# A change to a kernel

A Trainium2 kernel in raw Bass. Each change is traced through the code before it is run; then its result is given, and at the end why.

## The inputs

From the reference program:

~~~python
D_MODEL = 1024
BATCH = 1
SEQ = 1024
DEPTH = 2
GRID_W = 64
CTX_LEN = 256
HEAD_DIM = 64
BRANCH_W = D_MODEL // 2
MIX_W = 2 * BRANCH_W
NA_HEADS = BRANCH_W // HEAD_DIM
NA_WIN_ROWS = 8
NA_WIN_COLS = 16
GQA_HEADS = BRANCH_W // HEAD_DIM
GQA_KV_HEADS = 2
GQA_GROUP = GQA_HEADS // GQA_KV_HEADS
GQA_KV_W = GQA_KV_HEADS * HEAD_DIM
ROPE_THETA = 10000.0
ROPE_FREQS = HEAD_DIM // 4
Q_BLOCK = 128
RWKV_HEADS = BRANCH_W // HEAD_DIM
DECAY_LORA = 32
ICLR_LORA = 32
HY_WIDTH = BRANCH_W
HY_ORDER = 2
HY_POS_BANDS = 16
HY_POS_DIM = 1 + 2 * HY_POS_BANDS
HY_FILTER_HIDDEN = 64
HY_DECAY_TARGET = 1e-2
HY_FAST_DECAY_PCT = 0.3
HY_SLOW_DECAY_PCT = 1.5
NORM_EPS = 1e-6
RWKV_GN_EPS = 64e-5
N_ATTN_LAYERS = (DEPTH + 1) // 2
N_REC_LAYERS = DEPTH // 2
ATTN_SPLITS = (BRANCH_W, BRANCH_W, BRANCH_W, BRANCH_W, BRANCH_W, GQA_KV_W, GQA_KV_W, BRANCH_W)
ATTN_IN = 6 * BRANCH_W + 2 * GQA_KV_W
RWKV_SHIFT_W = 3 * BRANCH_W + 2 * DECAY_LORA + 2 * ICLR_LORA
DEPTH_2 = 1
CHUNK = 128
def setup_inputs(seed=0):
    out = dict(first_inputs(seed))
    for name, value in second_inputs(seed + 1).items():
        if name != "x":
            out[name + "_2"] = value
    return out
def setup_inputs(seed=0):
    import zlib
    import numpy as np
    out = dict(_drawn_inputs(seed))
    spreads = {}
    factors = {'gqa_q_gain': 6.051,
     'gqa_k_gain': 5.809,
     'rwkv_w_up': 3.58,
     'rwkv_gn_w': 4.69,
     'rwkv_gn_b': 3.771}
    for name, (base, spread) in spreads.items():
        noise = np.random.default_rng([zlib.crc32(name.encode()), seed]).standard_normal(out[name].shape)
        drawn = base * np.exp(spread * noise) if base else spread * noise
        out[name] = jnp.asarray(drawn.astype(out[name].dtype))
    for name, factor in factors.items():
        out[name] = (out[name] * factor).astype(out[name].dtype)
    return out
~~~

## The kernel

This version passes the check below. Parts that the changes do not touch are left out, as marked.

~~~python
from contextlib import ExitStack
import numpy as np
import concourse.bass as bass
from concourse import mybir
F32 = mybir.dt.float32
F32R = mybir.dt.float32r
ACT = mybir.ActivationFunctionType
ALU = mybir.AluOpType
AX = mybir.AxisListType
P = 128
D = 1024
KT = D // P
LAT = 1024
CTX = 256
# ... lines 15 to 17 left out
HD = 64
# ... lines 19 to 27 left out
        self.eng, self.sem, self.n = eng, sem, 0
# ... lines 29 to 32 left out
def high(eng, to, src):
    return eng.tensor_copy(to, src)
def low(eng, to, src, hi):
    return eng.tensor_tensor(to, src, hi.bitcast(F32), ALU.subtract)
class Stage:
# ... lines 38 to 43 left out
    def ps(self, name, shape=(P, 512), dt=F32):
        return self.stack.enter_context(self.nc.psum_tensor(f"{self.name}_{name}", list(shape), dt))
    def sem(self, name):
        s = self.stack.enter_context(self.nc.semaphore(f"{self.name}_{name}"))
        self.sems.append(s)
        return s
# ... lines 50 to 59 left out
def front_stage(nc, ap, ident, gains, mods, x, ctx, xT, table):
    RING = 4
    NT = LT + CT
    slots = {1: [0], 2: [1, 2], 3: [3], 4: [4, 5], 5: [6], 6: [7, 8], 7: [9]}
    pad, PADD, REP, table_in, table_out = table
    with Stage(nc, "front") as st:
# ... lines 66 to 89 left out
        with nc.Block() as block:
            @block.sync
            def _(sp):
                sp.dma_start(ident[:, :], ap["ident"]).then_inc(small_in, 16)
                at = 0
# ... lines 95 to 254 left out
        to = bass.ds(i * 2 * P + p * P, P)
# ... lines 256 to 263 left out
def norm_stage(nc, name, ident, tiles, xT, x_of, y_of=None, gate=None, y_row=None, z_row=None, z_out=None,
               modA=None, modB=None):
    lo, hi = tiles
    with Stage(nc, name) as st:
# ... lines 268 to 276 left out
        loaded = [st.sem(f"loaded{p}") for p in range(2)]
# ... lines 278 to 280 left out
        split = st.sem("split")
# ... lines 282 to 296 left out
        with nc.Fori(lo, hi) as i:
            with nc.Block() as block:
# ... lines 299 to 311 left out
                def _(act):
                    for n, (p, what) in enumerate(rms_of):
                        src = y[p] if what == "y" else x[p]
                        act.wait_ge(loaded[p], nload)
                        act.wait_ge(z_ready, n + 1)
                        nc.scalar.activation(sq[:, :], src[:, :], ACT.Square, accum_out=ss[:, n:n + 1]).then_inc(ss_ready, 1)
                        act.wait_ge(ms_ready, n + 1)
                        nc.scalar.activation(rs[:, n:n + 1], ss[:, n:n + 1], ACT.Sqrt).then_inc(rt_ready, 1)
                        if what == "n":
                            for b in range(2):
                                act.wait_ge(trans, 2 * p + b + 1)
                                for k in range(4 * b, 4 * b + 4, 1):
                                    nc.scalar.activation(
                                        xf[:, p, k, :], pt[2 * p + b][:, (k % 4) * P:(k % 4 + 1) * P],
                                        ACT.Identity, scale=modA[:, k:k + 1],
                                        bias=(modB[:, k:k + 1] if modB is not None else 0.0)).then_inc(evac, 1)
# ... lines 328 to 374 left out
def gemm_stage(nc, name, xT, kt, mt, w_of, nb, wn, out_of):
    R = 4 if mt % 4 == 0 else 5
# ... lines 377 to 379 left out
    with Stage(nc, name) as st:
# ... lines 381 to 386 left out
        summed = [st.sem(f"summed{r}") for r in range(R)]
        emptied = [st.sem(f"emptied{r}") for r in range(R)]
        stored = [st.sem(f"stored{r}") for r in range(R)]
        with nc.Block() as block:
# ... lines 391 to 411 left out
            def _(pe):
                for r in range(R):
                    pe.sem_inc(emptied[r], 1)
                with pe.Fori(0, nb) as j:
                    for b in range(2):
                        for m in range(mt):
# ... lines 418 to 425 left out
                            mm.then_inc(summed[r], 1)
            def evacuate(eng, j, b, m):
                r = m % R
                eng.wait_ge(summed[r], (j * 2 + b) * per + m // R + 1)
                eng.wait_ge(stored[r], (j * 2 + b) * per * 16 + m // R * 16 + 16)
            def program(eng, odd, evac, split):
                split(0, 0)
                def block_of(j, b, following):
                    mine = [m for m in range(mt) if m % 2 == odd]
                    for n, m in enumerate(mine):
                        evacuate(eng, j, b, m)
# ... lines 437 to 439 left out
                if nb > 1:
                    with eng.Fori(0, nb - 1) as j:
# ... lines 442 to 446 left out
            def _(act):
                def split(j, b):
                    act.wait_ge(w_in, (j * 2 + b) * 16 + 16)
                    for g in range(G):
                        ks = slice(g * kg, (g + 1) * kg)
                        nc.scalar.copy(wh[b][:, ks, :], w[:, ks, :]).then_inc(high_out, 1)
                def evac(j, b, m):
                    nc.scalar.copy(o[m % R][:, :], acc[m % R][:, 0:wn]).then_inc(emptied[m % R], 1)
                program(act, 1, evac, split)
            @block.vector
            def _(dve):
                def split(j, b):
                    for g in range(G):
                        ks = slice(g * kg, (g + 1) * kg)
                        dve.wait_ge(high_out, (j * 2 + b) * G + g + 1)
                        low(dve, wl[b][:, ks, :], w[:, ks, :], wh[b][:, ks, :]).then_inc(low_out, 1)
# ... lines 463 to 465 left out
def attn_prep_stage(nc, ap, ident, U, QT, pairs, rope_rows, row0):
    NH = 10
    lo, hi = pairs
    with Stage(nc, f"prep{lo}") as st:
# ... lines 470 to 478 left out
        pt = [st.ps(f"pt{i}") for i in range(8)]
        loaded = [st.sem(f"loaded{p}") for p in range(2)]
# ... lines 481 to 495 left out
        with nc.Fori(lo, hi) as i:
            with nc.Block() as block:
# ... lines 498 to 538 left out
                def _(dve):
                    link = Linked(dve, dve_seq)
                    for p in range(2):
                        dve.wait_ge(ss_ready, p + 1)
                        link(dve.tensor_reduce(ss[:, p, :], sq[:, :, :], AX.X, ALU.add))
# ... lines 544 to 555 left out
                        dve.wait_ge(dve_seq, link.n)
                        link(dve.tensor_tensor(xn[p][:, :, :], xn[p][:, :, :], cs[p][:, 0:1, :].to_broadcast([P, NH, HD]), ALU.mult))
                        dve.tensor_tensor(xn[p][:, :, :], xn[p][:, :, :], tmp[:, :, :], ALU.add).then_inc(roped, 1)
                        dve.wait_ge(roped, p + 1)
                    for p in range(2):
                        dve.wait_ge(trans, 4 + 2 * p + 1)
                        dve.tensor_copy(tb[:, 8:12, p * P:(p + 1) * P], pt[4 * p + 2][:, :].rearrange("p (b t) -> p b t", t=P)).then_inc(evac_v, 1)
# ... lines 563 to 573 stand in the diff
    kvs = sorted(set(kv_of))
    lead = [kv_of.index(g) for g in kvs]
    with Stage(nc, name) as st:
        q_raw = [st.sb(f"q_raw{i}", [P, NQ]) for i in range(2)]
        k_raw = [st.sb(f"k_raw{i}", [P, nk]) for i in range(2)]
        v = [st.sb(f"v{i}", [P, nk // P, HD]) for i in range(2)]
        if split:
            q_two = [st.sb(f"q_two{i}", [P, NQ], F32R) for i in range(2)]
            k_high = [st.sb(f"k_high{i}", [P, nk], F32R) for i in range(2)]
            k_low = [st.sb(f"k_low{i}", [P, nk], F32R) for i in range(2)]
        prob = [st.sb(f"prob{i}", [P, SMAX]) for i in range(2)]
        probT = [st.sb(f"probT{i}", [P, NT, P]) for i in range(2)]
        mx = st.sb("mx", [P, 2])
# ... lines 587 to 595 stand in the diff
            mask = st.sb("mask", [P, 5, 640])
            biased = [st.sb(f"biased{i}", [P, SMAX]) for i in range(2)]
        if causal is not None:
# ... lines 599 to 605 stand in the diff
        scored, maxed, probs, trans, turned, summed, normed, dve_seq, bias_ready = (st.sem(n) for n in (
            "scored", "maxed", "probs", "trans", "turned", "summed", "normed", "dve_seq", "bias_ready"))
# ... lines 608 to 614 stand in the diff
            groups.append([list(range(g, min(g + 4, len(tl)))) for g in range(0, len(tl), 4)])
        first = [0]
        for g in groups:
# ... lines 618 to 623 stand in the diff
            return kvs.index(kv_of[h])
        def scores_done(eng, w):
            eng.wait_ge(maxed if has_bias(w) else probs, w + 1)
        with nc.Block() as block:
            @block.sync
            def _(sp):
                def load(h):
                    g = kv(h)
                    if split:
                        if h >= 2:
                            sp.wait_ge(q_high_out, h - 1)
                            sp.wait_ge(q_low_out, h - 1)
                    else:
                        if h >= 2:
                            sp.wait_ge(scored, (h - 1) * NU)
                        else:
                            sp.wait_ge(zeroed, 4)
                    for r in range(2 if split else 1):
# ... lines 642 to 654 stand in the diff
                        for r in range(2):
                            sp.dma_start(table[h % 2][HD * r:HD * (r + 1), :].rearrange("p (j k) -> p j k", k=HD), table_in(h, r)).then_inc(table_loaded[h % 2], 16)
                load(0)
                if window is not None:
                    sp.dma_start(mask[:, :, :], window.rearrange("c p k -> p c k")).then_inc(const_in, 16)
                elif causal is not None:
                    sp.dma_start(mask[:, :], causal).then_inc(const_in, 16)
                load(1)
                for h in range(heads):
                    if h + 2 < heads:
                        load(h + 2)
                    if h % 2:
                        sp.wait_ge(normed, (h + 1) * NU)
# ... lines 668 to 696 stand in the diff
                        if h >= 2:
                            pool.wait_ge(maxed, (h - 1) * NU)
                        for c, off in enumerate((8, 6, 4, 2, 0)):
# ... lines 700 to 772 stand in the diff
                        act.wait_ge(summed, w - 1)
                    for i, tl in enumerate(groups[w]):
                        n = first[w] + i
# ... lines 776 to 789 stand in the diff
            def _(dve):
                link = Linked(dve, dve_seq)
                if not split:
                    for t in q_raw + k_raw:
                        dve.memset(t[:, :], 0.0).then_inc(zeroed, 1)
                if causal is not None:
# ... lines 796 to 807 stand in the diff
                        link(dve.tensor_copy(to[:, 0:CTX], src[:, 0:CTX]))
# ... lines 809 to 815 stand in the diff
                    link(dve.reciprocal(rden[:, w % 2:w % 2 + 1], den[:, w % 2:w % 2 + 1]))
# ... lines 817 to 823 stand in the diff
                    if w >= LA:
                        normalize(w - LA)
            st.clear()
PADR = 19
def na_stage(nc, ap, ident, U, QT, REP, O):
    start = [min(max(i - 2, 0), 3) for i in range(LT)]
    kind = [{8: 0, 6: 1, 4: 2, 2: 3, 0: 4}[2 * s - 2 * i + 8] for i, s in enumerate(start)]
    units = [dict(q=i * P, keys=[(LAT, CTX), (s * P, 640)], tiles=[8, 9] + [s + a for a in range(5)], bias=k)
             for i, (s, k) in enumerate(zip(start, kind))]
    units += [dict(q=LAT + i * P, keys=[(LAT, CTX)], tiles=[8, 9], bias=None) for i in range(CT)]
    qv = QT[0:HW, :].rearrange("(h d) t -> h d t", d=HD)
    kv = QT[HW:2 * HW, :].rearrange("(h d) t -> h d t", d=HD)
    vv = U[:, 1024:1536].rearrange("(m p) (h d) -> h p m d", p=P, d=HD)
    ov = O[:, 0:HW].rearrange("(x p) (j s d) -> j p x s d", p=P, s=2, d=HD)
    def table_in(h, r):
# ... lines 839 to 845 stand in the diff
    qv = QT[2 * HW:3 * HW, :].rearrange("(h d) t -> h d t", d=HD)
    kv = QT[3 * HW:3 * HW + 2 * HD, :].rearrange("(g d) t -> g d t", d=HD)
# ... lines 848 to 854 stand in the diff
    inv = (np.float32(10000.0) ** (-np.arange(16, dtype=np.float32) / np.float32(16))).astype(np.float32)
    ang = (pos[:, :, None] * inv).astype(np.float32)
    c, s = np.cos(ang), np.sin(ang)
    out = np.zeros((TOK, 2, 2, 2, 16), np.float32)
    out[:, 0] = 1.0
    out[:LAT, 0] = c[:, :, None, :]
    out[:LAT, 1, :, 0], out[:LAT, 1, :, 1] = -s, s
    return out.reshape(TOK, 2, HD)
def window_mask():
    out = np.full((5, P, 640), -1e30, np.float32)
    for k, i in enumerate((0, 1, 3, 6, 7)):
        s = min(max(i - 2, 0), 3)
        for p in range(P):
            qr, qc = 2 * i + p // 64, p % 64
            r0, c0 = min(max(qr - 4, 0), 8), min(max(qc - 8, 0), 48)
            for r in range(10):
                if r0 <= 2 * s + r < r0 + 8:
                    out[k, p, 64 * r + c0:64 * r + c0 + 16] = 0.0
# ... lines 873 to 877 left out
C = 64
# ... lines 879 to 894 left out
def rwkv_feature_stage(nc, ap, ident, U2, FE, segments):
    place = [(row0 + i * P, out0 + i * P) for tiles, row0, out0 in segments for i in range(tiles)]
    NT = len(place)
    with Stage(nc, "feat") as st:
# ... lines 899 to 911 left out
        pz = [st.ps(f"pz{b}", (P, 4 * HW)) for b in range(2)]
        names = ("const_in", "zeroed", "summed", "shifted", "tanh", "trans", "turned", "lora_mm", "gates", "kk_raw", "sq_out", "ms_ready",
                 "rt_ready", "kk_ready", "done_v", "done_a", "done_p", "stored", "dve_seq")
        (const_in, zeroed, summed, shifted, tanh, trans, turned, lora_mm, gates, kk_raw, sq_out, ms_ready,
         rt_ready, kk_ready, done_v, done_a, done_p, stored, dve_seq) = (st.sem(n) for n in names)
        loaded = [st.sem(f"loaded{b}") for b in range(2)]
# ... lines 918 to 921 left out
        with nc.Block() as block:
            @block.sync
            def _(sp):
                def load(n):
                    if n >= 2:
                        sp.wait_ge(shifted, n - 1)
                        sp.wait_ge(summed, n - 1)
# ... lines 929 to 953 left out
            def _(pool):
                def add(n):
# ... lines 956 to 960 left out
                    pool.tensor_tensor(s[b][:, :], u[b][0][:, :], u[b][2][:, :], ALU.add).then_inc(summed, 1)
# ... lines 962 to 972 left out
            def _(act):
                def begin(n):
# ... lines 975 to 979 left out
                    nc.scalar.copy(lora[:, 1, :, 0:32], s[b][:, 1600:1664].rearrange("p (j r) -> p j r", r=32)).then_inc(tanh, 1)
                    if n >= 2:
                        act.wait_ge(stored, 16 * (n - 1))
                    nc.scalar.copy(field(n, 0), split(s[b][:, 0:512]))
# ... lines 984 to 987 left out
                    nc.scalar.copy(loraT[:, :, :], pz[b][:, 0:2 * P].rearrange("p (a t) -> p a t", a=2)).then_inc(turned, 1)
# ... lines 989 to 1027 left out
            def _(dve):
# ... lines 1029 to 1034 left out
                def begin(n):
                    b = n % 2
                    dve.wait_ge(summed, n + 1)
# ... lines 1038 to 1066 left out
def rwkv_scan_stage(nc, ap, ident, FE, Y):
    NP2 = HEADS // 2
    LEV = 6
    with Stage(nc, "scan") as st:
        tri = st.sb("tri", [P, 4, P])
        masks = st.sb("masks", [P, 16, C])
        one = st.sb("one", [P, 1])
        S = [[st.sb(f"S{d}{c}", [P, NP2, C]) for c in range(2)] for d in range(2)]
# ... lines 1075 to 1087 left out
        X = [st.sb(f"X{d}", [P, LEV, NP2, P]) for d in range(2)]
# ... lines 1089 to 1101 left out
        HALF = [slice(0, C), slice(C, P)]
        def at(d, n):
# ... lines 1104 to 1108 left out
        def mixed(eng, d, n):
            if emits(n):
                eng.wait_ge(e[d]["ys_mm"], n - CCH + 1)
            else:
                eng.wait_ge(e[d]["s_mm"], n + 1)
# ... lines 1114 to 1127 left out
        with nc.Block() as block:
            @block.sync
            def _(sp):
                sp.dma_start(tri[:, :, :], ap["tri"]).then_inc(const_in, 16)
                sp.dma_start(masks[:, :, :], ap["scan_masks"]).then_inc(const_in, 16)
                def load(n):
                    for d in range(2):
# ... lines 1135 to 1137 left out
                        for b in range(2):
                            sp.dma_start(F[d][n % 3][HALF[b], 0:3, :, :], FEv[at(d, n)][:, b, 0:3 * 256]).then_inc(e[d][f"loaded{n % 3}_"], 16)
                            sp.dma_start(F[d][n % 3][HALF[b], 3:6, :, :], FEv[at(d, n)][:, b, (3 + 3 * d) * 256:(6 + 3 * d) * 256]).then_inc(e[d][f"loaded{n % 3}_"], 16)
# ... lines 1141 to 1143 left out
                for n in range(NCH):
                    if n + 3 < NCH:
                        load(n + 3)
                    if emits(n):
                        for d in range(2):
                            sp.wait_ge(e[d]["y_out"], n - CCH + 1)
                            for b in range(2):
                                sp.dma_start(Yv[d][at(d, n) - CCH, b], Yo[d][n % 2][HALF[b], :, :]).then_inc(e[d][f"stored{n % 2}_"], 16)
# ... lines 1152 to 1155 left out
            def _(pe):
# ... lines 1157 to 1168 left out
                def turn(n, x):
                    to = (2, 1, 0, 1)[x]
                    for d in range(2):
# ... lines 1172 to 1179 left out
                        src = qa[d][:, x // 2, :, :] if x % 2 == 0 else qk[d][n % 2][:, 1 - x // 2, :, :]
# ... lines 1181 to 1250 left out
                pieces = {(1, 1): ((0, 0), (0, 1)), (2, 0): ((0, 2),), (3, 0): ((0, 3),), (4, 0): ((1, 0),), (4, 1): ((1, 1), (1, 2)), (5, 0): ((1, 3),)}
# ... lines 1252 to 1521 left out
    for before in (True, False):
# ... lines 1523 to 1530 left out
def hyena_conv3_stage(nc, ap, U2, HX):
    W3 = 3 * HW
    with Stage(nc, "conv3") as st:
# ... lines 1534 to 1537 left out
        loaded = [st.sem(f"loaded{p}") for p in range(2)]
# ... lines 1539 to 1547 left out
        with nc.Fori(0, LT // 2) as i:
            with nc.Block() as block:
                @block.sync
                def _(sp):
                    for p in range(2):
                        for a in range(3):
                            src = rows(U2[LAT0 + a - 1:LAT0 + a - 1 + LAT, HY0:HY0 + W3], True)
# ... lines 1555 to 1576 left out
def hyena_stage(nc, ap, HX, O):
    with Stage(nc, "hy") as st:
# ... lines 1579 to 1583 left out
        with Stage(nc, "hyp") as sr:
# ... lines 1585 to 1593 left out
            work = (zs, t0, t1, od)
# ... lines 1595 to 1799 left out
def hyena_convolve(nc, ap, HX, z, KS, Y, rk, Fm, f_in, work, O):
    zs, od = work[0], work[3]
    order = [(q, e) for e in range(2) for q in range(4)]
    with Stage(nc, "inv") as st:
# ... lines 1804 to 1808 left out
        skip_in, x_in, summed, z_out, y_out, z_mm, copied, taken, y_ready, stored, seq = (st.sem(n) for n in (
            "skip_in", "x_in", "summed", "z_out", "y_out", "z_mm", "copied", "taken", "y_ready", "stored", "seq"))
        g_in = [st.sem(f"g_in{i}") for i in range(LT)]
        with nc.Block() as block:
            @block.sync
            def _(sp):
# ... lines 1815 to 1826 left out
                ov = O[0:LAT, HW:D].rearrange("(q p e) d -> q e p d", p=P, e=2)
                for i, (q, e) in enumerate(order):
                    sp.wait_ge(y_out, i + 1)
                    sp.dma_start(ov[q, e], z[:, q, e, :]).then_inc(stored, 16)
                sp.wait_ge(stored, 16 * LT)
            @block.tensor
            def _(pe):
                def inverse(o):
                    for js in ((0, 1, 2), (3,)):
                        for i, (q, e) in enumerate(order):
# ... lines 1837 to 1845 left out
                            if js[-1] == 3:
                                mm.then_inc(summed, 1)
# ... lines 1848 to 1862 left out
            def _(act):
                for n in range(8):
# ... lines 1865 to 1867 left out
                    nc.scalar.copy(od[n % 2][:, :], bank[2 * (n % 4) + 1][:, :]).then_inc(copied, 1)
            @block.vector
            def _(dve):
# ... lines 1871 to 1879 left out
                def finish(o, out):
                    for i, (q, e) in enumerate(order):
                        dve.wait_ge(summed, LT * o + i + 1)
# ... lines 1883 to 1887 left out
                for j in range(4):
# ... lines 1889 to 1892 left out
                    if j == 0:
                        dve.wait_ge(summed, LT)
# ... lines 1895 to 1898 left out
def hyena_constants():
# ... lines 1900 to 1908 left out
    window = np.exp(-t[:, None] * np.abs(deltas)).astype(f)[place]
# ... lines 1910 to 1922 left out
def rwkv_readout_stage(nc, ap, FE, Y, O):
    GN_EPS = 64e-5
    with Stage(nc, "read") as st:
# ... lines 1926 to 1932 left out
        loaded = [st.sem(f"loaded{p}") for p in range(2)]
# ... lines 1934 to 1942 left out
        with nc.Fori(0, LT // 2) as i:
            with nc.Block() as block:
# ... lines 1945 to 1964 left out
                def heads(x):
# ... lines 1966 to 1977 left out
                def _(dve):
                    link = Linked(dve, seq)
                    for p in range(2):
# ... lines 1981 to 1983 left out
                        link(dve.tensor_reduce(m[p][:, 0, :], heads(yy), AX.X, ALU.add))
                        link(dve.tensor_scalar(m[p][:, 0, :], m[p][:, 0, :], 1.0 / HD, None, ALU.mult))
                        dve.tensor_tensor(heads(yy), heads(yy), m[p][:, 0, :].unsqueeze(2).to_broadcast([P, HEADS, HD]), ALU.subtract).then_inc(centred, 1)
                        dve.wait_ge(pseq, 4 * p + 4)
                        link(dve.tensor_reduce(m[p][:, 2, :], heads(f[p][:, 2, :]), AX.X, ALU.add))
                        link(dve.tensor_tensor(heads(f[p][:, 1, :]), heads(f[p][:, 1, :]), m[p][:, 2, :].unsqueeze(2).to_broadcast([P, HEADS, HD]), ALU.mult))
                        dve.wait_ge(squared, p + 1)
                        link(dve.tensor_reduce(m[p][:, 1, :], heads(sq[p][:, :]), AX.X, ALU.add))
# ... lines 1992 to 1994 left out
                        link(dve.tensor_tensor(heads(yy), heads(yy), m[p][:, 1, :].unsqueeze(2).to_broadcast([P, HEADS, HD]), ALU.mult))
# ... lines 1996 to 1999 left out
def forget_stage(nc, ap, U3, keep):
    with Stage(nc, "forget") as st:
# ... lines 2002 to 2006 left out
        pc = st.ps("pc")
        loaded, x_ready, exped, lns, lf, mm_done, seq = (st.sem(n) for n in ("loaded", "x_ready", "exped", "lns", "lf", "mm_done", "seq"))
        with nc.Block() as block:
# ... lines 2010 to 2015 left out
            def _(act):
                act.wait_ge(x_ready, 1)
                nc.scalar.activation(g[:, :, :], g[:, :, :], ACT.Exp).then_inc(exped, 1)
                act.wait_ge(exped, 1)
                nc.scalar.activation(g[:, :, :], g[:, :, :], ACT.Ln, bias=1.0).then_inc(lns, 1)
# ... lines 2021 to 2043 left out
def fox_prep_stage(nc, ident, U3, csum, QF):
    with Stage(nc, "foxp") as st:
# ... lines 2046 to 2048 left out
        pt = [st.ps(f"pt{i}") for i in range(8)]
        loaded = [st.sem(f"loaded{p}") for p in range(2)]
# ... lines 2051 to 2053 left out
        with nc.Fori(0, LT // 2) as i:
            with nc.Block() as block:
# ... lines 2056 to 2080 left out
                def _(act):
                    for p in range(2):
                        for g in (0, 2):
                            act.wait_ge(trans, 4 * p + g + 1)
                            nc.scalar.copy(tb[:, 4 * g:4 * g + 4, p * P:(p + 1) * P], pt[4 * p + g][0:KF, :].rearrange("p (b t) -> p b t", t=P)).then_inc(evac_a, 1)
# ... lines 2086 to 2089 left out
                        for g in range(4):
                            for n in range(4):
                                mm = pe.transpose(pt[4 * p + g][0:KF, n * P:(n + 1) * P], aug[p][:, 4 * g + n, :], ident[:, :])
                            mm.then_inc(trans, 1)
            st.clear()
def fox_stage(nc, ap, ident, U3, QF, O):
    units = [dict(q=i * P, keys=[(0, P * (i + 1))], tiles=list(range(i + 1)), bias=None) for i in range(LT)]
# ... lines 2097 to 2103 stand in the diff
        u = [st.sb(f"u{p}", [P, D]) for p in range(2)]
        t = [st.sb(f"t{p}", [P, HW]) for p in range(2)]
        sq = [st.sb(f"sq{p}", [P, HW]) for p in range(2)]
        m = [st.sb(f"m{p}", [P, 2]) for p in range(2)]
        gb = st.sb("gb", [P, 2, HW])
        ws = st.sb("ws", [P, HEADS, P])
        wsT = st.sb("wsT", [P, HEADS, P])
# ... lines 2111 to 2113 left out
        pt = [st.ps(f"pt{i}") for i in range(3)]
        pm = [st.ps(f"pm{i}") for i in range(2)]
        const_in, trans, gelu, centred, squared, ms_ready, rt_ready, v_ready, mixed, done, stored, seq = (st.sem(n) for n in (
            "const_in", "trans", "gelu", "centred", "squared", "ms_ready", "rt_ready", "v_ready", "mixed", "done", "stored", "seq"))
        loaded = [st.sem(f"loaded{p}") for p in range(2)]
# ... lines 2119 to 2140 left out
        with nc.Fori(0, LT // 2) as i:
            with nc.Block() as block:
# ... lines 2143 to 2169 left out
                def _(dve):
                    link = Linked(dve, seq)
                    for p in range(2):
                        v = u[p][:, HW:D]
                        dve.wait_ge(gelu, p + 1)
                        link(dve.tensor_reduce(m[p][:, 0:1], v, AX.X, ALU.add))
# ... lines 2176 to 2192 left out
def project_stage(nc, name, ident, nt, xT, o_of, w_dram, x_of, mod_of, gates_of=None, o_gain=None, gate_of=None,
                  y_row=None, z_row=None, z_out=None):
    with Stage(nc, name) as st:
# ... lines 2196 to 2206 left out
        pt = [st.ps(f"pt{b}") for b in range(2)]
        acc = [st.ps(f"acc{b}", (P, D)) for b in range(2)]
        pn = [st.ps(f"pn{b}") for b in range(2)]
# ... lines 2210 to 2212 left out
        (row_in, w_high, w_low, silu, gated, turned, o_high_a, o_high_v, o_low, summed, emptied, z_ready, ss_ready,
         ms_ready, rt_ready, xn_ready, flipped, evac, split, zz, stored, seq, o_ss, o_ms, o_rt, o_evac) = (st.sem(n) for n in (
            "row_in", "w_high", "w_low", "silu", "gated", "turned", "o_high_a", "o_high_v", "o_low", "summed", "emptied", "z_ready",
# ... lines 2216 to 2224 left out
        with nc.Block() as block:
# ... lines 2226 to 2268 left out
            def _(pe):
# ... lines 2270 to 2277 left out
                def product(m):
# ... lines 2279 to 2294 left out
                    mm.then_inc(summed, 1)
# ... lines 2296 to 2312 left out
            def _(act):
# ... lines 2314 to 2324 left out
                def o_evacuate(m):
                    if gates_of:
                        act.wait_ge(turned, 2 * m + 1)
                        nc.scalar.copy(xT[0][:, 0:4, tile(m)], four(pt[0])).then_inc(o_high_a, 1)
# ... lines 2329 to 2337 left out
                def square(m, r):
                    first_z = 1 if y_row is not None else 0
                    if r < first_z:
                        act.wait_ge(summed, m + 1)
# ... lines 2342 to 2360 left out
                def evacuate(m):
                    scale, bias = mod_of(m)
# ... lines 2363 to 2370 left out
                for k in range(KT):
                    act.wait_ge(w_in[k % 2], 16 * (k // 2 + 1))
                    nc.scalar.copy(wh[:, k, :], raw[k % 2][:, :]).then_inc(w_high, 1)
# ... lines 2374 to 2490 left out
def ffn_in_stage(nc, ap, xT, hT):
    turns = FF // P // 2
    wv = ap["w_ffn_in_2"][0].rearrange("(k p) (u j b n) -> j b u p k n", p=P, u=2, b=2, n=P)
    with Stage(nc, "ffi") as st:
# ... lines 2495 to 2499 left out
        w_in, high_out, low_out, summed = ([st.sem(f"{n}{u}") for u in range(2)] for n in ("w_in", "high_out", "low_out", "summed"))
        silu, done = st.sem("silu"), st.sem("done")
        def tiles(eng, tile):
# ... lines 2503 to 2569 left out
def ffn_out_stage(nc, w, hT, out):
    kt = FF // P
    wv = w.rearrange("(k p) (h n) -> h k p n", p=P, n=512)
    ov = out.rearrange("(m p) (h n) -> h m p n", p=P, n=512)
    with Stage(nc, "g8") as st:
# ... lines 2575 to 2582 left out
        h_high, h_low, w_high, w_low, step_done, summed, emptied_a, emptied_v, stored = (st.sem(n) for n in (
# ... lines 2584 to 2660 left out
def gemm(nc, name, xT, kt, mt, w, out, n0, n, wn, row_of=lambda m: m * P):
    assert n % (2 * wn) == 0
    wv = w[:, n0:n0 + n].rearrange("(k p) (j b n) -> j b p k n", p=P, b=2, n=wn)
    ov = out[:, n0:n0 + n].rearrange("r (j b n) -> j b r n", b=2, n=wn)
# ... lines 2665 to 2668 left out
def build(nc, ap, out, scratch, part="ab"):
    U1 = scratch("U1", (TOK, ATTN_IN))
    QT = scratch("QT", (13 * P, TOK))
    PADD = scratch("PADD", (HEADS, PADR, P))
    REP = scratch("REP", (HD, HEADS, PADR, P))
# ... lines 2674 to 2690 left out
    with Stage(nc, "main") as st:
        ident = st.sb("ident", [P, P])
        gains = st.sb("gains", [P, 3, KT])
        mods = {"rec": mod_tiles(st, "rec")}
        with Stage(nc, "la") as s0:
            mods["attn"] = mod_tiles(s0, "attn")
            A, B, G = mods["attn"]
            with Stage(nc, "l1") as s1:
                xT = [s1.sb(n, [P, KT, TOK], F32R) for n in ("x_high", "x_low")]
                pad = s1.sb("pad", [HEADS, PADR, P])
                table_in, table_out = s1.sem("table_in"), s1.sem("table_out")
# ... lines 2702 to 2752 left out
def constants():
    tri, scan_masks = scan_constants()
    feats, window, dft, idft, alt = hyena_constants()
    s, t = np.meshgrid(np.arange(P), np.arange(P), indexing="ij")
    return dict(ident=np.eye(P, dtype=np.float32), rope=rope_table(), window_mask=window_mask(), tri=tri, scan_masks=scan_masks,
                hy_feats=feats, hy_window=window, dft=dft, idft=idft, alternate=alt,
                tri128=(s <= t).astype(np.float32),
                causal_mask=np.where(s >= t, 0.0, -1e30).astype(np.float32))
# ... lines 2761 to 2772 left out
    data = {name: np.ascontiguousarray(inputs[name]) for name in _INS}
# ... lines 2774 to 2781 left out
~~~

## The check

Each version is built for the chip and then run in the instruction-level simulator with its race detector on. The run must end, and the outputs must be finite and agree with the reference within bounds. A version can fail by a data race, a semaphore race, a deadlock, NaN or inf, wrong values, a read of memory that it has not written, or a refusal by the build. The simulator fills memory that was never written with NaN and refuses most reads of bytes that still belong to an earlier tile.

## Change 1, to the kernel above

~~~diff
--- before.py
+++ after.py
@@ -563,11 +563,12 @@
                         dve.wait_ge(trans, 4 + 2 * p + 2)
                         dve.tensor_copy(tb[:, 12, p * P:(p + 1) * P], pt[4 * p + 3][:, 0:P]).then_inc(evac_v, 1)
             st.clear()
-def attention_stage(nc, name, ident, K, nk, units, heads, kv_of, q_in, k_in, v_in, o_out, LA, split, table_in=None, window=None, causal=None):
+def attention_stage(nc, name, ident, K, nk, units, heads, kv_of, q_in, k_in, v_in, o_out, LA, shared, split, table_in=None, window=None, causal=None):
     SMAX = max(sum(n for _, n in u["keys"]) for u in units)
     NB = (SMAX + 511) // 512
-    NS = LA
-    NPT = 8 - NB * NS - 2
+    NPT = 2
+    HALF = 512 * NB - 256 if shared else 512 * NB
+    NPO = 1 if shared else 2
     NQ = max(u["q"] for u in units) + P
     NT = (SMAX + P - 1) // P
     NU = len(units)
@@ -587,9 +588,10 @@
         den = st.sb("den", [P, 2])
         rden = st.sb("rden", [P, 2])
         o = [st.sb(f"o{i}", [P, NU, 2, HD]) for i in range(2)]
-        scores = [st.ps(f"scores{i}", [P, 512 * NB]) for i in range(NS)]
+        both = st.ps("scores", [P, 2 * HALF])
+        scores = [both[:, i * HALF:(i + 1) * HALF] for i in range(2)]
         pt = [st.ps(f"pt{i}") for i in range(NPT)]
-        po = [st.ps(f"po{i}") for i in range(2)]
+        po = [st.ps(f"po{i}") for i in range(NPO)]
         if window is not None:
             table = [st.sb(f"table{i}", [P, 18 * HD]) for i in range(2)]
             bias = [st.sb(f"bias{i}", [P, 5, 640]) for i in range(2)]
@@ -599,7 +601,8 @@
             mask = st.sb("mask", [P, P])
         const_in, zeroed = st.sem("const_in"), st.sem("zeroed")
         loaded = [st.sem(f"loaded{i}") for i in range(2)]
-        kv_loaded = [st.sem(f"kv_loaded{i}") for i in range(2)]
+        k_loaded = [st.sem(f"k_loaded{i}") for i in range(2)]
+        v_loaded = [st.sem(f"v_loaded{i}") for i in range(2)]
         table_loaded = [st.sem(f"table_loaded{i}") for i in range(2)]
         stored = [st.sem(f"stored{i}") for i in range(2)]
         q_high_out, q_low_out, k_high_out, k_low_out = (st.sem(n) for n in ("q_high_out", "q_low_out", "k_high_out", "k_low_out"))
@@ -608,7 +611,6 @@
         work = [(h, x) for h in range(heads) for x in range(NU)]
         N = len(work)
         QN = 32 if split else 16
-        KN = 48 if split else 32
         groups = []
         for h, x in work:
             tl = units[x]["tiles"]
@@ -618,6 +620,17 @@
             first.append(first[-1] + len(g))
         def width(w):
             return sum(n for _, n in units[work[w][1]]["keys"])
+        def at0(w):
+            return 256 if shared and w % 2 and width(w) < HALF else 0
+        def parts(w):
+            out, at = [], at0(w)
+            for c0, n in units[work[w][1]]["keys"]:
+                while n:
+                    m = min(n, 512 - (at + w % 2 * HALF) % 512)
+                    out.append((at, c0, m))
+                    at, c0, n = at + m, c0 + m, n - m
+            mine = [p for p in out if shared and (p[0] + w % 2 * HALF) // 512 == NB - 1]
+            return [p for p in out if p not in mine], mine
         def has_bias(w):
             return window is not None and units[work[w][1]]["bias"] is not None
         def kv(h):
@@ -642,13 +655,16 @@
                         sp.dma_start(q_raw[h % 2][r * HD:r * HD + K, :], q_in(h)).then_inc(loaded[h % 2], 16)
                     if lead[g] == h:
                         if g >= 2:
-                            sp.wait_ge(summed, lead[g - 1] * NU)
                             if split:
                                 sp.wait_ge(k_high_out, g - 1)
                                 sp.wait_ge(k_low_out, g - 1)
+                            else:
+                                sp.wait_ge(scored, lead[g - 1] * NU)
                         for r in range(2 if split else 1):
-                            sp.dma_start(k_raw[g % 2][r * HD:r * HD + K, :], k_in(kv_of[h])).then_inc(kv_loaded[g % 2], 16)
-                        sp.dma_start(v[g % 2][:, :, :], v_in(kv_of[h])).then_inc(kv_loaded[g % 2], 16)
+                            sp.dma_start(k_raw[g % 2][r * HD:r * HD + K, :], k_in(kv_of[h])).then_inc(k_loaded[g % 2], 16)
+                        if g >= 2:
+                            sp.wait_ge(summed, lead[g - 1] * NU)
+                        sp.dma_start(v[g % 2][:, :, :], v_in(kv_of[h])).then_inc(v_loaded[g % 2], 16)
                     if window is not None:
                         if h >= 2:
                             sp.wait_ge(bias_ready, 5 * (h - 1))
@@ -668,29 +684,30 @@
                         sp.dma_start(o_out(h // 2), o[h // 2 % 2][:, :, :, :]).then_inc(stored[h // 2 % 2], 16)
                 for i in range(2):
                     sp.wait_ge(stored[i], 16 * (heads // 4))
-            def halves(eng, h):
-                g = kv(h)
-                eng.wait_ge(loaded[h % 2], QN * (h // 2 + 1))
-                if h >= 2:
-                    eng.wait_ge(scored, (h - 1) * NU)
-                return g
             @block.gpsimd
             def _(pool):
                 for h in range(heads if split else 0):
-                    g = halves(pool, h)
+                    g = kv(h)
                     if h:
-                        pool.wait_ge(k_low_out, kv(h - 1) + 1)
+                        pool.wait_ge(q_low_out, h)
                         if window is not None:
                             pool.wait_ge(bias_ready, 5 * h)
+                    if lead[g] == h:
+                        pool.wait_ge(k_loaded[g % 2], QN * (g // 2 + 1))
+                        if g >= 2:
+                            pool.wait_ge(scored, lead[g - 1] * NU)
+                        high(pool, k_high[g % 2][:, :], k_raw[g % 2][:, :]).then_inc(k_high_out, 1)
+                        pool.wait_ge(k_high_out, g + 1)
+                        low(pool, k_low[g % 2][:, :], k_raw[g % 2][:, :], k_high[g % 2][:, :]).then_inc(k_low_out, 1)
+                    pool.wait_ge(k_low_out, g + 1)
+                    pool.wait_ge(loaded[h % 2], QN * (h // 2 + 1))
+                    if h >= 2:
+                        pool.wait_ge(scored, (h - 1) * NU)
+                    high(pool, q_two[h % 2][:, :], q_raw[h % 2][:, :]).then_inc(q_high_out, 1)
                     pool.wait_ge(q_high_out, h + 1)
                     low(pool, q_two[h % 2][HD:P, :], q_raw[h % 2][HD:P, :], q_two[h % 2][HD:P, :]).then_inc(q_low_out, 1)
-                    pool.wait_ge(q_low_out, h + 1)
-                    if lead[g] == h:
-                        pool.wait_ge(k_high_out, g + 1)
-                        if g >= 2:
-                            pool.wait_ge(scored, lead[g - 1] * NU)
-                        low(pool, k_low[g % 2][:, :], k_raw[g % 2][:, :], k_high[g % 2][:, :]).then_inc(k_low_out, 1)
                     if window is not None:
+                        pool.wait_ge(q_low_out, h + 1)
                         if h == 0:
                             pool.wait_ge(const_in, 16)
                         pool.wait_ge(table_loaded[h % 2], 32 * (h // 2 + 1))
@@ -700,73 +717,88 @@
                             pool.tensor_tensor(bias[h % 2][:, c, :], table[h % 2][:, off * HD:off * HD + 640], mask[:, c, :], ALU.add).then_inc(bias_ready, 1)
             @block.tensor
             def _(pe):
-                def score(w):
+                def score(w, late=0):
                     h, x = work[w]
-                    u, g, at = units[x], kv(h), 0
-                    if x == 0:
+                    u, g = units[x], kv(h)
+                    if x == 0 and not late:
                         if split:
                             pe.wait_ge(q_low_out, h + 1)
                             pe.wait_ge(k_low_out, g + 1)
                         else:
                             pe.wait_ge(loaded[h % 2], QN * (h // 2 + 1))
-                        pe.wait_ge(kv_loaded[g % 2], KN * (g // 2 + 1))
-                    if w >= NS:
-                        scores_done(pe, w - NS)
-                    pieces = []
-                    for c0, n in u["keys"]:
-                        while n:
-                            m = min(n, 512 - at % 512)
-                            pieces.append((at, c0, m))
-                            at, c0, n = at + m, c0 + m, n - m
+                            pe.wait_ge(k_loaded[g % 2], QN * (g // 2 + 1))
+                    if shared and late:
+                        if w:
+                            scores_done(pe, w - 1)
+                    elif w >= 2:
+                        scores_done(pe, w - 2)
+                    pieces = parts(w)[late]
                     qs = slice(u["q"], u["q"] + P)
                     for at, c0, m in pieces:
-                        to = scores[w % NS][:, at:at + m]
+                        to = scores[w % 2][:, at:at + m]
                         if split:
                             pe.matmul(to, q_two[h % 2][:, qs], k_high[g % 2][:, c0:c0 + m], start=True, stop=False)
                             mm = pe.matmul(to, q_two[h % 2][:, qs], k_low[g % 2][:, c0:c0 + m], start=False, stop=True)
                         else:
                             mm = pe.matmul(to, q_raw[h % 2][:, qs], k_raw[g % 2][:, c0:c0 + m], start=True, stop=True)
-                    mm.then_inc(scored, 1)
-                def mix(w):
-                    h, x = work[w]
-                    u, g = units[x], kv(h)
-                    pe.wait_ge(probs, w + 1)
+                    if late or not parts(w)[1]:
+                        mm.then_inc(scored, 1)
+                def turning(w, some):
+                    if 0 in some:
+                        pe.wait_ge(probs, w + 1)
                     for i, tl in enumerate(groups[w]):
                         n = first[w] + i
+                        if i not in some:
+                            continue
                         if n >= NPT:
                             pe.wait_ge(turned, n - NPT + 1)
                         for a, t in enumerate(tl):
                             mm = pe.transpose(pt[n % NPT][:, a * P:(a + 1) * P], prob[w % 2][:, t * P:(t + 1) * P], ident[:, :])
                         mm.then_inc(trans, 1)
-                    if w >= 2:
-                        pe.wait_ge(normed, w - 1)
+                def mix(w):
+                    h, x = work[w]
+                    u, g = units[x], kv(h)
+                    if x == 0:
+                        pe.wait_ge(v_loaded[g % 2], 16 * (g // 2 + 1))
+                    if w >= NPO:
+                        pe.wait_ge(normed, w - NPO + 1)
                     for i, tl in enumerate(groups[w]):
                         pe.wait_ge(turned, first[w] + i + 1)
                         for t in tl:
-                            mm = pe.matmul(po[w % 2][:, 0:HD], probT[w % 2][:, t, :], v[g % 2][:, u["tiles"][t], :],
+                            mm = pe.matmul(po[w % NPO][:, 0:HD], probT[w % 2][:, t, :], v[g % 2][:, u["tiles"][t], :],
                                            start=(t == 0), stop=(t == len(u["tiles"]) - 1))
                     mm.then_inc(summed, 1)
-                for w in range(N + LA):
-                    if w < N:
-                        score(w)
-                    if w >= LA:
-                        mix(w - LA)
+                if shared:
+                    score(0)
+                    score(1)
+                    if parts(0)[1]:
+                        score(0, 1)
+                    for w in range(1, N + 1):
+                        if w < N and parts(w)[1]:
+                            score(w, 1)
+                        turning(w - 1, (0, 1))
+                        if w + 1 < N:
+                            score(w + 1)
+                        turning(w - 1, (2,))
+                        mix(w - 1)
+                else:
+                    for w in range(N + LA):
+                        if w >= LA:
+                            turning(w - LA, (0, 1))
+                        if w < N:
+                            score(w)
+                        if w >= LA:
+                            mix(w - LA)
             @block.scalar
             def _(act):
-                def halve(h):
-                    g = halves(act, h)
-                    nc.scalar.copy(q_two[h % 2][:, :], q_raw[h % 2][:, :]).then_inc(q_high_out, 1)
-                    if lead[g] == h:
-                        act.wait_ge(kv_loaded[g % 2], KN * (g // 2 + 1))
-                        nc.scalar.copy(k_high[g % 2][:, :], k_raw[g % 2][:, :]).then_inc(k_high_out, 1)
                 def softmax(w):
-                    n = width(w)
+                    n, a = width(w), at0(w)
                     act.wait_ge(maxed, w + 1)
                     if w >= 2:
                         act.wait_ge(trans, first[w - 1])
                         act.wait_ge(normed, w - 1)
-                    src = biased[w % 2] if has_bias(w) else scores[w % NS]
-                    nc.scalar.activation(prob[w % 2][:, 0:n], src[:, 0:n], ACT.Exp, bias=mx[:, w % 2:w % 2 + 1],
+                    src = biased[w % 2] if has_bias(w) else scores[w % 2]
+                    nc.scalar.activation(prob[w % 2][:, 0:n], src[:, a:a + n], ACT.Exp, bias=mx[:, w % 2:w % 2 + 1],
                                          accum_out=den[:, w % 2:w % 2 + 1]).then_inc(probs, 1)
                 def turn(w):
                     if w >= 2:
@@ -776,14 +808,9 @@
                         act.wait_ge(trans, n + 1)
                         nc.scalar.copy(probT[w % 2][:, tl[0]:tl[-1] + 1, :],
                                        pt[n % NPT][:, 0:len(tl) * P].rearrange("p (b t) -> p b t", t=P)).then_inc(turned, 1)
-                if split:
-                    halve(0)
-                    halve(1)
                 for w in range(N + LA):
                     if w >= LA:
                         turn(w - LA)
-                        if split and work[w - LA][1] == 0 and 2 <= work[w - LA][0] + 1 < heads:
-                            halve(work[w - LA][0] + 1)
                     if 0 <= w - LA + 1 < N:
                         softmax(w - LA + 1)
             @block.vector
@@ -796,12 +823,12 @@
                     dve.wait_ge(const_in, 16)
                 def maximum(w):
                     h, x = work[w]
-                    u, n, src = units[x], width(w), scores[w % NS]
+                    u, n, a, src = units[x], width(w), at0(w), scores[w % 2]
                     dve.wait_ge(scored, w + 1)
                     if w >= 2:
                         dve.wait_ge(probs, w - 1)
                     if has_bias(w):
-                        dve.wait_ge(bias_ready, 5 * (h + 1))
+                        dve.wait_ge(bias_ready, 5 * h + u["bias"] + 1)
                         to = biased[w % 2]
                         dve.tensor_tensor(to[:, CTX:CTX + 640], src[:, CTX:CTX + 640], bias[h % 2][:, u["bias"], :], ALU.add).then_inc(dve_seq, 1)
                         link.n += 1
@@ -809,7 +836,7 @@
                         src = to
                     if causal is not None:
                         link(dve.tensor_tensor(src[:, n - P:n], src[:, n - P:n], mask[:, :], ALU.add))
-                    dve.tensor_reduce(mx[:, w % 2:w % 2 + 1], src[:, 0:n], AX.X, ALU.max, negate=True).then_inc(maxed, 1)
+                    dve.tensor_reduce(mx[:, w % 2:w % 2 + 1], src[:, a:a + n], AX.X, ALU.max, negate=True).then_inc(maxed, 1)
                 def normalize(w):
                     h, x = work[w]
                     dve.wait_ge(probs, w + 1)
@@ -817,7 +844,7 @@
                     dve.wait_ge(summed, w + 1)
                     if x == 0 and h % 2 == 0 and h >= 4:
                         dve.wait_ge(stored[h // 2 % 2], 16 * (h // 4))
-                    dve.tensor_scalar(o[h // 2 % 2][:, x, h % 2, :], po[w % 2][:, 0:HD], rden[:, w % 2:w % 2 + 1], None, ALU.mult).then_inc(normed, 1)
+                    dve.tensor_scalar(o[h // 2 % 2][:, x, h % 2, :], po[w % NPO][:, 0:HD], rden[:, w % 2:w % 2 + 1], None, ALU.mult).then_inc(normed, 1)
                 for w in range(N + LA):
                     if w < N:
                         maximum(w)
@@ -839,7 +866,7 @@
         return bass.AP(tensor=REP.tensor, offset=(1 - r) * P + HD - 1 + h * PADR * P,
                        ap=[[HEADS * PADR * P - 1, HD], [P, 18], [1, HD]])
     attention_stage(nc, "na", ident, HD, TOK, units, HEADS, list(range(HEADS)), lambda h: qv[h], lambda g: kv[g], lambda g: vv[g], lambda j: ov[j],
-                    2, True, table_in=table_in, window=ap["window_mask"])
+                    2, False, True, table_in=table_in, window=ap["window_mask"])
 def gqa_stage(nc, ap, ident, U, QT, O):
     units = [dict(q=i * P, keys=[(0, TOK)], tiles=list(range(10)), bias=None) for i in range(LT)]
     units += [dict(q=LAT + i * P, keys=[(LAT, CTX)], tiles=[8, 9], bias=None) for i in range(CT)]
@@ -848,7 +875,7 @@
     vv = U[:, 2688:2816].rearrange("(m p) (g d) -> g p m d", p=P, d=HD)
     ov = O[:, HW:2 * HW].rearrange("(x p) (j s d) -> j p x s d", p=P, s=2, d=HD)
     attention_stage(nc, "gqa", ident, HD, TOK, units, HEADS, [h // 4 for h in range(HEADS)], lambda h: qv[h], lambda g: kv[g], lambda g: vv[g],
-                    lambda j: ov[j], 1, True)
+                    lambda j: ov[j], 1, True, True)
 def rope_table():
     t = np.arange(LAT)
     pos = np.stack([t // 64, t % 64], -1).astype(np.float32)
@@ -2097,7 +2124,7 @@
     vv = U3[:, 2048:2560].rearrange("(m p) (h d) -> h p m d", p=P, d=HD)
     ov = O[:, HW:D].rearrange("(x p) (j s d) -> j p x s d", p=P, s=2, d=HD)
     attention_stage(nc, "fox", ident, KF, LAT, units, HEADS, list(range(HEADS)), lambda h: QF[h], lambda g: QF[HEADS + g], lambda g: vv[g],
-                    lambda j: ov[j], 2, False, causal=ap["causal_mask"])
+                    lambda j: ov[j], 2, False, False, causal=ap["causal_mask"])
 def spatial_stage(nc, ap, ident, U3, O):
     LN_EPS = 1e-5
     with Stage(nc, "sgu") as st:
~~~

### Trace

1. The hunks, in order.
- Signature: adds `shared`. `NPT` becomes 2, `HALF` and `NPO` appear, `NS` goes.
- PSUM: one tensor `both` is sliced into two `scores`; `po` has `NPO` tiles.
- Semaphores: `kv_loaded` splits into `k_loaded` and `v_loaded`; `KN` goes.
- `at0` and `parts` place the score pieces; the pieces in bank `NB - 1` are "late".
- SP load: K and V get separate waits.
- `halves` and ACT's `halve` go; Pool does both `high` and `low`.
- PE: `score(w, late)`, `turning` and `mix`, with a new order.
- ACT and DVE: offset `a`, `scores[w % 2]`, an earlier bias wait, `po[w % NPO]`.
- Callers: na and fox pass shared False, gqa passes True.

2. PSUM space. For gqa, SMAX is 1280, NB 3 and HALF 1536-256=1280. `both` is 2560 fp32 = 10240 bytes = 5 banks; with pt 2 and po 1 that makes 8. For na (SMAX 896) and fox (1024), NB is 2 and HALF 1024, giving 4+2+2 = 8. All fit exactly. The new semaphores amount to two more names.

3. Do the pieces stay inside a bank?
- gqa, even w, width 1280: (0,0,512), (512,512,512), (1024,1024,256). The third lies in bank 2 and is late.
- Odd w, base 1280: the first length is 512-256=256, giving (0,0,256) in the upper half of bank 2, which is late; then (256,256,512) in bank 3 and (768,768,512) in bank 4.
- Units 8 and 9 have width 256. Even w uses bank 0. Odd w has `at0` 256, so column 1536, bank 3. Neither has a late piece.
- NU is 10, so parity of w equals parity of x in every head.
- na: 256, then 256 and 384, as `512 - (at + ...) % 512` gives with HALF 1024.

No piece crosses a bank. The readers use `a:a + n`, which is 256:512 for odd context units and matches.

4. Is shared bank 2 written while another engine reads it? The late part of w waits `scores_done(pe, w - 1)`, and without a window that is `probs >= w`. Softmax(w-1) is the last reader of unit w-1, since its maximum came before it through `maxed`. The early part of w+1 goes to banks 3 and 4 (or 0 and 1) while unit w is read from 0 to 2 (or 2 to 4), and it waits for unit w-1. DVE's maximum(8) may run beside softmax(7): bank 0 against banks 2 to 4. Maximum(9) in bank 3 beside softmax(8) in bank 0 is also disjoint, and early(9) waited for unit 7. Maximum(10) needs late(10), after probs 10. No collision.

5. Accumulation flags. The Trainium skill's PSUM page says a first matmul clears the bits of the whole bank but not data. The late `start=True` clears bits beside unit w-1's values, which are finished and already read. Each high/low pair is issued back to back, so no open sum loses its bits.

6. Is `scored` raised once per unit and in order? At the start, score(0) and score(1) raise nothing and score(0,1) makes it 1. At w=1, late(1) makes 2. At w=7, late(7) makes 8, then score(8) has no late part and makes 9. At w=8, score(9) makes 10. At w=9, early(10) raises nothing; at w=10, late(10) makes 11. The order is unit order, so the `scored >= (h-1)*NU` waits keep their meaning. At w=80 no score remains and turning(79), mix(79) end the loop.

7. Can gqa's new order block? In iteration w, late(w) needs probs w; that needs maxed w, and maximum(w-1) precedes normalize(w-2) on DVE. Turning(w-1) sends groups 0 and 1, then group 2 waits `turned` for the group two back, which ACT's turn(w-1) supplies because it comes before softmax(w). Mix(w-1) needs normed w-1, from normalize(w-2), after maximum(w-1), whose scores are complete. Nothing waits on a later PE instruction.

8. Non-shared order: turning(w-2) now precedes score(w). It needs probs w-1, from softmax(w-2) on scores issued two trips earlier; ACT runs it at its own trip w-1. Only groups (0, 1) are turned: na has 7 tiles and fox at most 8, so two groups each. No group is lost, and the `turned` wait that `mix` makes is met.

9. Removed ACT work: who writes q_two and k_high now? Pool's `high` writes all 128 partitions of each, then waits on `q_high_out` or `k_high_out` before `low`. Both operands are SBUF, legal for Pool, and `low` there already wrote F32R. Each core reads the partitions it wrote itself. Before overwriting, Pool waits `scored, (h - 1) * NU` for q and `scored, lead[g - 1] * NU` for k. q_raw and k_raw are filled by two 64-row DMAs, and the waits are QN=32 on `loaded` and `k_loaded`.

10. SP reloads. k_raw waits for `k_high_out` and `k_low_out` at g-1 when split, else `scored` at lead[g-1]*NU: fox g=2 waits 8, the whole of head 0. v waits summed at lead[g-1]*NU after the K DMA. PE waits `k_loaded` (directly in fox, through Pool otherwise) and mix waits `v_loaded` at x==0. Fox QN is 16 and one K DMA gives 16. Two DMAs never share one semaphore in flight, because each reload follows a wait proving that the earlier count was consumed.

11. Does Pool's serial order block in na? Head h+1's split follows bias h, which needs maxed (h-1)*10 and table h, itself behind summed (h-1)*10. Score((h+1)*10) comes after mixes through (h+1)*10-3, so these are already met. For gqa, load(4) follows normed 20 while scoring is still free to reach head 3. No cycle.

12. The bias wait `5 * h + u["bias"] + 1`: Pool writes c = 0..4 in order, and kinds run 0,1,2,2,2,2,3,4, so plane c is complete at count 5h+c+1. Reuse two heads later waits maxed (h-1)*NU, which covers every reader.

13. `po` with NPO 1: mix(w) waits normed w, so normalize(w-1) has read it. With NPO 2 the wait is w-1, as before. The prob and probT waits are unchanged and still name the right units.

14. Weighing. No fault was found. The riskiest new access is the late write into bank 2, held by `scores_done(pe, w - 1)`. Residual doubt lies in Pool's F32R rounding copy and in the unseen parts of `Stage`. The forecast is a pass.

Verdict before the run: it passes the check (chance of passing: 88 in 100).

### Result

The version passed the check. It also gave the right result on a Trainium2 chip.

## Why change 1 passed

A near version failed with a data race:

~~~text
RaceCondition: Serialization hazard (Pool instruction with Q7 core 0 reading SBUF partitions 64-79 then Pool instruction with Q7 core 4 reading SBUF partitions 64-79): the earlier instruction is Pool instruction #81 and engine Pool is only synchronized with Pool instructions through #80 when the current instruction issues; two Q7 cores both reading, or both writing, the same 16 SBUF partitions at the same time can corrupt data and hang the Pool engine (seen on trn2 hardware). Make the Pool engine wait for the earlier instruction's completion before it issues the current one.
Earlier instruction:
[cut]
~~~

From that version to this one:

~~~diff
--- before.py
+++ after.py
@@ -689,12 +689,12 @@
                 for h in range(heads if split else 0):
                     g = kv(h)
+                    if h:
+                        pool.wait_ge(q_low_out, h)
+                        if window is not None:
+                            pool.wait_ge(bias_ready, 5 * h)
                     if lead[g] == h:
                         pool.wait_ge(k_loaded[g % 2], QN * (g // 2 + 1))
                         if g >= 2:
                             pool.wait_ge(scored, lead[g - 1] * NU)
-                        if h:
-                            pool.wait_ge(q_low_out, h)
-                            if window is not None:
-                                pool.wait_ge(bias_ready, 5 * h)
                         high(pool, k_high[g % 2][:, :], k_raw[g % 2][:, :]).then_inc(k_high_out, 1)
                         pool.wait_ge(k_high_out, g + 1)
~~~

The weak place is Pool's move from one head to the next. `low(pool, q_two[h % 2][HD:P, :], ...)` starts at partition 64, so core 0 serves 64-79. The following full-width `high` starts at 0, so core 4 serves 64-79.

The line that keeps this right is `pool.wait_ge(q_low_out, h)`, run for every `h > 0`. The near version had it only under `if lead[g] == h:`. In gqa, `h // 4` gives one lead per four heads, so the second head skipped it. The waits it still made, on `k_low_out`, `loaded` and `q_high_out` of the previous head, do not cover the last `low`.

The message fits this: Pool is synchronized through #80 but not #81, with core 0 then core 4 reading 64-79. The pair is likely the `low` of one gqa head and the `high` of the next; the cut message names neither. In na every head leads, and `pool.wait_ge(q_low_out, h + 1)` precedes the bias work.

The deciding rule, two cores reading the same 16 partitions, comes from the message. The Trainium skill's GPSIMD page adds that consecutive Pool instructions are no barrier between cores, but states only a stale read after a write.

The trace in hindsight. The forecast was right, but no step tested the core shift between heads, and `pool.wait_ge(q_low_out, h)` is never mentioned; steps 3 to 7 close the PSUM and order risks.

Step 9 is false: "Each core reads the partitions it wrote itself". In `low` on `[HD:P]`, core 0 takes 64-79, which core 4 wrote in `high`; `pool.wait_ge(q_high_out, h + 1)` protects it.

Step 10 is false: "Two DMAs never share one semaphore in flight". With `split`, both `r` loads of a head raise one `loaded`, and both K loads one `k_loaded`; waiting for all 32 makes that sound.

Step 8's "two groups each" is too strong: na's context units, with 2 tiles, and fox's first four units have one group. Two is the most, so its conclusion that no group is lost stands.

The result settles step 14's doubts on the F32R copy and the unseen `Stage` parts.

To carry over. When work moves onto Pool and its instructions start at different partitions, count the cores from each operand's start and find, on every loop path including heads that skip a conditional block, the completion wait between two that share 16 partitions.
